# A change to a kernel

A Trainium2 kernel in Tile. Each change is traced through the code before it is run; then its result is given, and at the end why.

## The inputs

From the reference program:

~~~python
D_MODEL = 1024
BATCH = 1
SEQ = 1024
DEPTH = 1
EPS = 1e-6
POOL_WINDOWS = (2, 4, 8, 16)
N_POOL_GROUPS = len(POOL_WINDOWS)
POOL_WIDTH = D_MODEL // 2
POOL_GC = POOL_WIDTH // N_POOL_GROUPS
HEAD_DIM = 64
N_Q_HEADS = (D_MODEL // 2) // HEAD_DIM
N_KV_HEADS = 2
GROUP = N_Q_HEADS // N_KV_HEADS
ATTN_WIDTH = N_Q_HEADS * HEAD_DIM
KV_WIDTH = N_KV_HEADS * HEAD_DIM
WINDOW = 128
BLOCK = 128
NEG_INF = -1e30
ROPE_THETA = 500000.0
ROT_DIM = HEAD_DIM // 4
N_BRANCHES = 2
GATE_WIDTH = N_BRANCHES * D_MODEL
IN_SPLITS = (POOL_WIDTH, POOL_WIDTH + ATTN_WIDTH, POOL_WIDTH + ATTN_WIDTH + KV_WIDTH,
             POOL_WIDTH + ATTN_WIDTH + 2 * KV_WIDTH)
IN_WIDTH = POOL_WIDTH + ATTN_WIDTH + 2 * KV_WIDTH + GATE_WIDTH
D_FF = 4 * D_MODEL
kernel_name = "hybrid_pool_swa_sink_gated_block"
_drawn_inputs = setup_inputs
def setup_inputs(seed: int = 0) -> dict:
    key = jax.random.key(seed)
    ks = jax.random.split(key, 16)
    nrm = jax.random.normal
    f32 = jnp.float32
    def gain(k):
        return 1.0 + 0.1 * nrm(k, (DEPTH, D_MODEL), f32)
    return {
        "x": nrm(ks[0], (BATCH, SEQ, D_MODEL), f32),
        "g_mix_pre": gain(ks[1]),
        "w_in": nrm(ks[2], (DEPTH, D_MODEL, IN_WIDTH), f32) * D_MODEL ** -0.5,
        "b_in": 0.02 * nrm(ks[3], (DEPTH, IN_WIDTH), f32),
        "w_pool": nrm(ks[4], (DEPTH, N_POOL_GROUPS, POOL_GC, POOL_GC), f32) * POOL_GC ** -0.5,
        "pool_scale": 1.0 + 0.1 * nrm(ks[5], (DEPTH, POOL_WIDTH), f32),
        "attn_sinks": 0.5 * nrm(ks[6], (DEPTH, N_Q_HEADS), f32),
        "w_branch_pool": nrm(ks[7], (DEPTH, POOL_WIDTH, D_MODEL), f32) * POOL_WIDTH ** -0.5,
        "w_branch_attn": nrm(ks[8], (DEPTH, ATTN_WIDTH, D_MODEL), f32) * ATTN_WIDTH ** -0.5,
        "w_out": nrm(ks[9], (DEPTH, D_MODEL, D_MODEL), f32) * D_MODEL ** -0.5,
        "g_mix_post": gain(ks[10]),
        "g_mlp_pre": gain(ks[11]),
        "w_up": nrm(ks[12], (DEPTH, D_MODEL, D_FF), f32) * D_MODEL ** -0.5,
        "w_down": nrm(ks[13], (DEPTH, D_FF, D_MODEL), f32) * D_FF ** -0.5,
        "g_mlp_post": gain(ks[14]),
    }
def setup_inputs(seed=0):
    import zlib
    import numpy as np
    out = dict(_drawn_inputs(seed))
    spreads = {}
    factors = {'b_in': 3.3, 'attn_sinks': 8.0}
    for name, (base, spread) in spreads.items():
        noise = np.random.default_rng([zlib.crc32(name.encode()), seed]).standard_normal(out[name].shape)
        drawn = base * np.exp(spread * noise) if base else spread * noise
        out[name] = __import__('jax').numpy.asarray(drawn.astype(out[name].dtype))
    for name, factor in factors.items():
        out[name] = (out[name] * factor).astype(out[name].dtype)
    return out
~~~

## The kernel

This version passes the check below. Parts that the changes do not touch are left out, as marked.

~~~python
import numpy as np
from contextlib import ExitStack
import concourse.bass as bass
import concourse.tile as tile
from concourse import mybir
from concourse._compat import with_exitstack
F32 = mybir.dt.float32
F32R = mybir.dt.float32r
AF = mybir.ActivationFunctionType
ALU = mybir.AluOpType
AX = mybir.AxisListType
P = 128
S = 1024
D = 1024
NT = S // P
NK = D // P
EPS = 1e-6
NEG = -1e30
WINDOWS = (2, 4, 8, 16)
NH = 8
HD = 64
ROT = 16
THETA = 500000.0
F = 4096
NF = F // P
HEAD_ORDER = (0, 4, 1, 5, 2, 6, 3, 7)
PASSES = ((0, 0), (0, 1), (1, 0))
C_ID = 0
C_MASK = C_ID + P
C_COS = C_MASK + 2 * P
C_SIN = C_COS + NT * 8
C_CNT = C_SIN + NT * 8
C_N = C_CNT + 16
V_G = 0
V_BU = V_G + 8
V_BG = V_BU + 4
V_PS = V_BG + 16
V_ONE = V_PS + 4
V_N = V_ONE + 1
@with_exitstack
def block_kernel(ctx: ExitStack, tc, xt, x, consts, vecs, sinks, b_qkv, g_post, g_mlp, g_mlp_post,
# ... lines 42 to 44 left out
    cp = ctx.enter_context(tc.tile_pool(name="cp", bufs=1))
    bcp = ctx.enter_context(tc.tile_pool(name="bcp", bufs=2))
    st = ctx.enter_context(tc.tile_pool(name="st", bufs=3))
    wp = ctx.enter_context(tc.tile_pool(name="wp", bufs=6))
    sp = ctx.enter_context(tc.tile_pool(name="sp", bufs=3))
    psa_pool = tc.tile_pool(name="psa", bufs=1, space=bass.MemoryType.PSUM)
# ... lines 51 to 53 left out
    def nm(s):
        cnt[0] += 1
        return f"{s}_{cnt[0]}"
    def stage(shape):
        return st.tile([P] + shape, F32, tag="st", name=nm("st"))
    def wslot(shape):
        return wp.tile([P] + shape, F32R, tag="wh", name=nm("wh"))
    yp_pool = tc.tile_pool(name="yy", bufs=4, side="right")
    yy = yp_pool.__enter__()
    ga_ = ctx.enter_context(tc.tile_pool(name="ga", bufs=6))
    ap_pool = tc.tile_pool(name="ap", bufs=1)
    ap_ = ap_pool.__enter__()
    def at(tag, bufs, shape, dt=F32):
        return ap_.tile([P] + shape, dt, tag=tag, name=nm(tag), bufs=bufs)
    def bank(tag, shape=None):
        return psum["pool"].tile([P] + (shape or [512]), F32, tag=tag, name=nm(tag), bufs=psum["bufs"][tag])
    def small(n=8, tag="sm"):
        return sp.tile([P, n], F32, tag=tag, name=nm(tag))
    def flat(t):
        return t.rearrange("p a b -> p (a b)")
    def f32(ap):
        return ap.bitcast(F32)
    def split(hi, lo, src, eng=dve, first=None):
        if first is None:
            act.copy(hi, src)
        else:
            first.tensor_copy(hi, src)
        eng.tensor_tensor(lo, src, f32(hi), ALU.subtract)
# ... lines 82 to 96 left out
    ROOT_D = D ** -0.5
# ... lines 98 to 116 left out
    cst = cp.tile([P, C_N], F32, name="cst")
    vec = cp.tile([P, V_N], F32, name="vec")
    snk = cp.tile([P, NH], F32, name="snk")
    nsnk = cp.tile([P, NH], F32, name="nsnk")
    r1 = cp.tile([P, NT], F32, name="r1")
    eps = cp.tile([P, 1], F32, name="eps")
    zeros = cp.tile([P, P], F32R, name="zeros")
# ... lines 124 to 127 left out
    pad = sp.tile([P, 32], F32, name="pad", bufs=1)
# ... lines 129 to 135 left out
    def bcast(src, n):
        t = bcp.tile([P, 1024], F32, tag="bc", name=nm("bc"))
        nc.sync.dma_start(t[:, :n], src.unsqueeze(0).broadcast_to([P, n]))
        return t
    xpool = tc.tile_pool(name="xp", bufs=16, side="right", reuse_waits="tile")
    xp = xpool.__enter__()
    xs_ = []
    wq, wkv = [], []
    def mm_q(n, k, bq):
        for j, (xh, h) in enumerate(PASSES):
            pe.matmul(bq, xs_[k][n // 4][:, xh, n % 4 * P:(n % 4 + 1) * P], wq[k][:, h, :],
                      start=k == 0 and j == 0, stop=k == NK - 1 and j == 2)
    def bkv_of(n):
        return bkv[n // 2 * 2][:, n % 2, :] if n < 4 else bkv[n][:, 0, :]
    def mm_kv(n, k, joint=False):
        for j, (xh, h) in enumerate(PASSES):
            pe.matmul(bkv_of(n), xs_[k][n // 4][:, xh, n % 4 * P:(n % 4 + 1) * P],
                      wkv[k // 2][:, h, k % 2, :], start=k == 0 and j == 0 and not (joint and n % 2),
                      stop=k == NK - 1 and j == 2 and not (joint and n % 2 == 0))
# ... lines 155 to 160 left out
    def scaled(t, xs, gk, th, a, b):
        src = xs[:, th * 512 + a:th * 512 + b]
        act.activation(t[:, 0, a:b], src, AF.Identity, scale=gk)
        dve.scalar_tensor_tensor(t[:, 1, a:b], src, gk, f32(t[:, 0, a:b]), ALU.mult, ALU.subtract)
    later = []
    ssq = small()
    def square_row(n):
        t = at(*(("qkv", 3) if n % 2 == 0 else ("s4", 4)), [S])
        nc.sync.dma_start(t, x[n])
        act.activation(t, t, AF.Square, accum_out=ssq[:, n:n + 1])
    for k in range(NK):
# ... lines 172 to 189 left out
        halves_ = [xp.tile([P, 2, 512], F32R, tag="x", name=nm("x")) for _ in range(2)]
        gk = vec[:, V_G + k:V_G + k + 1]
        q = wslot([2, 512]) if k < 6 else ga_.tile([P, 2, 512], F32R, tag="ga", name=nm("wq"))
        if k % 2 == 0:
            wkv.append(ga_.tile([P, 2, 2, 256], F32R, tag="ga", name=nm("wkv")))
# ... lines 195 to 227 left out
    def tf_of(n):
        if n not in tfs:
            tfs[n] = flat(yy.tile([P, 2, 512], F32, tag="y", name=nm("tf"))) if n in (2, 3, 7) else at("qkv", 3, [1024])
        return tfs[n]
    def pre_q(n):
        dve.scalar_tensor_tensor(tf_of(n)[:, :512], bq[n], r1[:, n:n + 1], bq_b[:, :512], ALU.mult, ALU.add)
    def pre_kv(n):
        dve.scalar_tensor_tensor(tf_of(n)[:, 512:768], bkv_of(n), r1[:, n:n + 1], bq_b[:, 512:768], ALU.mult, ALU.add)
    def rotate(n):
        tf = tf_of(n)
        t = tf[:, :768].rearrange("p (h d) -> p h d", d=HD)
        c = cst[:, C_COS + 8 * n:C_COS + 8 * n + 8].unsqueeze(1).unsqueeze(1).broadcast_to([P, 10, 2, 8])
        s = cst[:, C_SIN + 8 * n:C_SIN + 8 * n + 8].unsqueeze(1).unsqueeze(1).broadcast_to([P, 10, 2, 8])
        rot = t[:, :10, :ROT].rearrange("p h (a b) -> p h a b", a=2)
        a = tf[:, 768:928].rearrange("p (h a b) -> p h a b", a=2, b=8)
        b = sp.tile([P, 10, 2, 8], F32, tag="rb", name=nm("rb"), bufs=1)
        eng = pool if n else dve
        eng.tensor_tensor(a, rot, c, ALU.mult)
        eng.tensor_tensor(b, rot, s, ALU.mult)
        eng.tensor_tensor(rot[:, :, 0, :], a[:, :, 0, :], b[:, :, 1, :], ALU.subtract)
        eng.tensor_tensor(rot[:, :, 1, :], a[:, :, 1, :], b[:, :, 0, :], ALU.add)
    vfs = {}
    def split_v(src, tag, bufs):
        t = at(tag, bufs, [6, HD], F32R)
        pool.memset(f32(t[:, ::5, :]), 0.0)
        split(t[:, 1::3, :], t[:, 2:4, :], src, pool, pool)
        return flat(t)
    def post_qkv(n):
        tf = tfs.pop(n)
        t = tf[:, :768].rearrange("p (h d) -> p h d", d=HD)
        bt, bk = bank("mm"), bank("mm")
        for m in range(4):
            pe.transpose(bt[:, m * P:(m + 1) * P], tf[:, m * P:(m + 1) * P], ident)
        pe.transpose(bk[:, :P], tf[:, 512:640], ident)
        qt = at("qt", 2, [2, 512], F32R)
        split(qt[:, 0, :], qt[:, 1, :], bt)
        ks = slice(n * P, (n + 1) * P)
        split(khi[:, ks], klo[:, ks], bk[:, :P])
        qts[n] = qt
        vf = at("vf", 3, [2, HD])
        pool.tensor_copy(vf, t[:, 10:12, :])
        vfs[n] = vf
        vs[n] = split_v(vf, "v", 4)
        if n:
            dv = at("df", 1, [2, HD])
            pool.tensor_tensor(dv, vf, vfs.pop(n - 1), ALU.subtract)
            dvs[n] = split_v(dv, "dv", 3)
    scores = {}
    SCALE = HD ** -0.5
    def wide(ap):
        return ap.unsqueeze(1).unsqueeze(1).broadcast_to([P, 2, 2, P])
    def score_all(n):
        for g in range(2):
            score(n, g)
# ... lines 282 to 299 left out
    def score_prev(n, g):
        s4, other = prev.pop((n, g))
        dve.copy_predicated(s4, wide(from_prev), other)
    def softmax_max(n):
        s8 = scores[n].rearrange("p a b k -> p (a b) k")
        nmx, es, den = (sp.tile([P, NH], F32, tag=t, name=nm(t)) for t in ("nmx", "es", "den"))
        dve.tensor_reduce(nmx, s8, AX.X, ALU.max)
        dve.scalar_tensor_tensor(nmx, nmx, -SCALE, nsnk, ALU.mult, ALU.min)
        dve.tensor_tensor(es, snk, nmx, ALU.add)
        soft[n] = s8, nmx, es, den
    def softmax_exp(n, heads):
        s8, nmx, es, den = soft[n]
        if heads[0] == 0:
            act.activation(es, es, AF.Exp)
        for h in heads:
            act.activation(s8[:, h], s8[:, h], AF.Exp, scale=SCALE, bias=nmx[:, h:h + 1], accum_out=den[:, h:h + 1])
    def softmax_scale(n):
        s8, nmx, es, den = soft.pop(n)
        dve.tensor_tensor(den, den, es, ALU.add)
        dve.reciprocal(den, den)
        dve.tensor_tensor(s8, s8, den.unsqueeze(2).broadcast_to([P, NH, P]), ALU.mult)
    probs = {}
    def attend_t(n):
        s8 = scores.pop(n)
        pt = [at("s4", 4, [NH, P], F32R) for _ in range(2)]
        bs = bank("sc", [2, 4, P])
        for kv in range(2):
            for m in range(4):
                pe.transpose(bs[:, kv, m], s8[:, kv, m], ident)
        for kv in range(2):
            split(*(t[:, 4 * kv:4 * kv + 4] for t in pt), bs[:, kv])
        probs[n] = pt, None
    def attend_own(n):
        if n:
            pt = probs[n][0]
            pc = [at("s4", 4, [NH, P], F32R) for _ in range(2)]
            for t, s in zip(pc, pt):
                dve.tensor_tensor(t, f32(s), own_t.unsqueeze(1).broadcast_to([P, NH, P]), ALU.mult)
            probs[n] = pt, pc
    WINDOW = ((HD, 0), (3 * HD, 4 * HD))
    def attend_v(n):
        pt, pc = probs.pop(n)
        yt = yy.tile([P, 2, 512], F32, tag="y", name=nm("yt"))
        vp = ((vs[n - 1], pt), (dvs[n], pc)) if n else ((vs[0], pt),)
        yb = bank("sc", [2, 512])
        mms = [(kv, v, p, ph) for v, p in vp for ph in range(2) for kv in range(2)]
        for j, (kv, v, p, ph) in enumerate(mms):
            c = WINDOW[kv][ph]
            pe.matmul(yb[:, kv], v[:, c:c + P], p[ph][:, 4 * kv:4 * kv + 4].rearrange("p i q -> p (i q)"),
                      start=j < 2, stop=j >= len(mms) - 2)
        act.copy(flat(yt), flat(yb))
        nc.sync.dma_start(y_dram[:, :, n * P:(n + 1) * P].rearrange("c p q -> p c q"),
                          flat(yt).rearrange("p (c q) -> p c q", q=P))
    rb = bcp.tile([P, 1024], F32, tag="bc", name="rb_all")
    def make_rb():
        row = z_dram[0][0]
        nc.sync.dma_start(row.rearrange("(n p) -> p n", p=P), r1)
        nc.sync.dma_start(rb, row.unsqueeze(0).broadcast_to([P, S]))
    def load_w(src, shape):
        ws = stage(shape)
        nc.sync.dma_start(ws, src)
        hi, lo = wslot(shape), wslot(shape)
        split(hi, lo, ws)
        return hi, lo
    def mm_fm(bs, whi, wlo, rhs, nk):
        for k in range(nk):
            for th in range(2):
                for hl in range(2):
                    pe.matmul(bs[th], whi[:, k, :], rhs(k, hl, th), start=k == 0 and hl == 0, stop=False)
            for th in range(2):
                pe.matmul(bs[th], wlo[:, k, :], rhs(k, 0, th), start=False, stop=k == nk - 1)
    def xr(k, hl, th):
        return xs_[k][th][:, hl, :]
    OPERAND = {1: "B11", 2: "B21", 3: "B22", 4: "T4", 5: "T1", 6: "T2", 7: "T3"}
    class Pairs:
        def __init__(self, src, big, result, close_first, close0, close1, close_third):
            self.src, self.big, self.result = src, big, result
            self.close_first, self.close0, self.close1 = close_first, close0, close1
            self.close_third = close_third
            self.chain, self.fifth, self.f1 = {}, {}, {}
            self.X = {n: [None] * 4 for n in OPERAND.values()}
            self.raw, self.w, self.sums, self.f0, self.b1 = {}, {}, {}, {}, {}
        def load(self, f, t=None):
            t = stage([NK, P]) if t is None else t
            nc.sync.dma_start(t, self.src[f])
            self.raw[f] = t
        def operand(self, p, i):
            r0, r1_ = self.raw[2 * p], self.raw.get(2 * p + 1)
            if i in (5, 6, 3):
                if p not in self.sums:
                    self.sums[p] = ga_.tile([P, 2, 4, P], F32, tag="ga", name=nm("ws"))
                    dve.tensor_tensor(self.sums[p][:, 0], r1_[:, :4], r1_[:, 4:], ALU.add)
                src, s2 = self.sums[p][:, 0], self.sums[p][:, 1]
                if i == 6:
                    dve.tensor_tensor(s2, src, r0[:, :4], ALU.subtract)
                    src = s2
                elif i == 3:
                    src = r0[:, 4:]
                    dve.tensor_tensor(src, src, s2, ALU.subtract)
            elif i == 7:
                src = r0[:, :4]
                dve.tensor_tensor(src, r0[:, :4], r1_[:, :4], ALU.subtract)
            else:
                src = r0[:, :4] if i == 1 else r0[:, 4:] if i == 2 else r1_[:, 4:]
            t = self.big([2, 4, P]) if i in (5, 6, 7) and p else wslot([2, 4, P])
            split(t[:, 0], t[:, 1], src)
            self.w[p, i] = t[:, 0], t[:, 1]
        def both(self, p, i, j, src, tile_):
            hi, lo = tile_([2, 4, P]), tile_([2, 4, P])
            split(hi, lo, src)
            self.w[p, i], self.w[p, j] = (hi[:, 0], lo[:, 0]), (hi[:, 1], lo[:, 1])
        def operands56(self, p, tile_=None):
            r0, r1_ = self.raw[2 * p], self.raw[2 * p + 1]
            t = self.sums[p] = ga_.tile([P, 2, 4, P], F32, tag="ga", name=nm("ws"))
            dve.tensor_tensor(t[:, 0], r1_[:, :4], r1_[:, 4:], ALU.add)
            dve.tensor_tensor(t[:, 1], t[:, 0], r0[:, :4], ALU.subtract)
            self.both(p, 5, 6, t, tile_ or self.big)
        def operands37(self, p, tile_=None):
            r0, r1_ = self.raw[2 * p], self.raw[2 * p + 1]
            t = self.sums.pop(p)
            dve.tensor_tensor(r0[:, 4:], r0[:, 4:], t[:, 1], ALU.subtract)
            dve.tensor_tensor(r0[:, :4], r0[:, :4], r1_[:, :4], ALU.subtract)
            self.both(p, 7, 3, r0.rearrange("p (a k) n -> p a k n", a=2), tile_ or self.big)
        def prepare(self, p):
            self.load(2 * p)
            self.operand(p, 1)
            self.operand(p, 2)
        def mm(self, b, p, i, kts=range(4), after=False):
            w, xo = self.w[p, i], self.X[OPERAND[i]]
            for kt in kts:
                for j, (wh, xh) in enumerate(PASSES):
                    x_ = xo[kt][xh] if isinstance(xo[kt], tuple) else xo[kt][:, xh, :]
                    pe.matmul(b, w[wh][:, kt, :], x_, start=not after and kt == 0 and j == 0,
                              stop=kt == 3 and j == 2, skip_group_check=after)
        def m1(self, p, b, f=None, chain=None):
            self.b1[p] = b
            self.mm(b, p, 1)
            self.f0[p] = self.result() if f is None else f
            if chain is None:
                act.copy(self.f0[p][:, 512:], b)
            else:
                self.start(p, chain, b)
        def start(self, p, b, src=None):
            act.copy(b, self.f0[p][:, 512:] if src is None else src)
            self.chain[p] = b
        def m6(self, p):
            b = self.chain[p]
            self.mm(b, p, 6, after=True)
            act.copy(self.f0[p][:, 512:], b)
        def m5(self, p, b):
            self.fifth[p] = b
            self.mm(b, p, 5)
        def m7(self, p, f1):
            b = self.chain[p]
            self.mm(b, p, 7, after=True)
            act.copy(f1[:, 512:], b)
            dve.tensor_tensor(f1[:, 512:], f1[:, 512:], self.fifth[p], ALU.add)
            self.f1[p] = f1
        def m4(self, p):
            b = self.chain.pop(p)
            self.mm(b, p, 4, after=True)
            self.close_third(2 * p + 1, self.f1.pop(p), b)
        def m3(self, p):
            f0, b = self.f0.pop(p), self.fifth.pop(p)
            u2 = f0[:, 512:]
            self.mm(b, p, 3, after=True)
            dve.tensor_tensor(u2, u2, b, ALU.add)
            self.close0(2 * p, f0)
        def m2(self, p):
            b = self.b1.pop(p)
            self.mm(b, p, 2, after=True)
            self.close_first(self.f0[p][:, :512], b)
        def rest(self, p, f1, b6, b7, b5, done=(), then=None, b4=None):
            f0 = self.f0.pop(p)
            u2 = f0[:, 512:]
            if 6 not in done:
                self.mm(b6, p, 6)
            dve.tensor_tensor(u2, u2, b6, ALU.add)
            if p in self.b1:
                self.f0[p] = f0
                self.m2(p)
            if 7 not in done:
                self.mm(b7, p, 7)
            v7 = f1[:, 512:] if b4 is None else f1[:, :512]
# ... lines 484 to 496 left out
            dve.tensor_tensor(u2, u2, b5, ALU.add)
            self.close0(2 * p, f0)
    wu, wb = {}, {}
    between, hurry, due = ([], []), [False], ([], [])
    def flush(todo):
        while todo:
            todo.pop(0)()
    def ar(shape):
        return ga_.tile([P] + shape, F32R, tag="ga", name=nm("ar"))
    def half(p, i):
        if i == 1:
            gt.f0[p] = ga_.tile([P, S], F32, tag="ga", name=nm("f0"))
        f, b = gt.f0[p], bank("mm")
        for kt in range(4):
            gt.mm(b, p, i, (kt,))
            if kt == 1:
                for th in range(2):
                    if hurry[0]:
                        due[th].append(lambda th=th: flush(between[th]))
                    else:
                        flush(between[th])
            yield 3 * 0.227
        act.copy(f[:, 512:] if i == 1 else f[:, :512], b)
        if i == 2:
            nc.sync.dma_start(f_spill(p), gt.f0.pop(p))
    def load_wb(gi):
        ws = stage([D])
        nc.sync.dma_start(ws, w_bp[gi])
        def parts():
            hi, lo = wb[gi] = wslot([D]), wslot([D])
            sc = vec[:, V_PS + gi:V_PS + gi + 1]
            act.activation(hi, ws, AF.Identity, scale=sc)
            dve.scalar_tensor_tensor(lo, ws, sc, f32(hi), ALU.mult, ALU.subtract)
        between[0].append(parts)
    def wb_mm(gi):
        whi, wlo = wb[gi]
        t = ga_.tile([P, D], F32, tag="ga", name=nm("wt"))
        bs = [bank("mm") for _ in range(2)]
        for dj, b in enumerate(bs):
            if dj:
                yield 3 * 0.227
            for j, (ph, w) in enumerate(((0, whi), (1, whi), (0, wlo))):
                pe.matmul(b, wpts[0][:, ph, gi, :], w[:, dj * 512:(dj + 1) * 512], start=j == 0, stop=j == 2)
        for dj, b in enumerate(bs):
            act.copy(t[:, dj * 512:(dj + 1) * 512], b)
        nc.sync.dma_start(wbp_dram[:, :, gi, :].rearrange("m c n -> c m n"), t.rearrange("c (m n) -> c m n", n=P))
        yield 3 * 0.227
    wpts = []
    spilled = (8, 9, 0, 1, 2, 3, 4, 5)
    def f_spill(p):
        return u_dram[2 * p - 16] if p > 7 else z_dram[2 * p]
    def others():
        for n in range(4, NT):
            bq[n] = bank("mm")
            for k in range(NK):
                mm_q(n, k, bq[n])
                if n == NT - 1 and k == 3:
                    flush(between[0])
                    flush(between[1])
                if k == NK - 1:
                    pre_q(n)
                yield 3 * 0.227
            if n == 5:
                gt.load(2 * spilled[0])
                between[0].append(lambda: gt.operand(spilled[0], 1))
            bkv[n] = bank("mm", [1, 256])
            for k in range(NK):
                mm_kv(n, k)
                if k == NK - 1:
                    pre_kv(n)
                    rotate(n)
                yield 3 * 0.12
        gt.load(2 * spilled[1])
        steps = [(p, i) for p in spilled for i in (1, 2)]
        for j, (p, i) in enumerate(steps):
            if j == 0:
                between[0].append(lambda: gt.operand(*steps[1]))
            if j + 2 < len(steps):
                between[0].append(lambda j=j: gt.operand(*steps[j + 2]))
            if i == 1 and p != spilled[0] and p != spilled[-1]:
                gt.load(2 * spilled[spilled.index(p) + 1])
            gi = 3 - j // 4
            if j % 4 == 1:
                load_wb(gi)
            yield from half(p, i)
            if j % 4 == 3:
                yield from wb_mm(gi)
    stream = others()
    owed = [0.0]
    def fill(t):
        owed[0] += t
        while owed[0] > 0:
            c = next(stream, None)
            if c is None:
                owed[0] = 0.0
                return
            owed[0] -= c
    def pool_in(gi, u, place):
        w = WINDOWS[gi]
        act.activation(u, u, AF.Identity, bias=vec[:, V_BU + gi:V_BU + gi + 1])
        src, step = u, 1
        while step < w:
            t = place()
            dve.tensor_tensor(t[:, step:], src[:, step:], src[:, :S - step], ALU.add)
            dve.tensor_copy(t[:, :step], src[:, :step])
            src, step = t, 2 * step
        dve.scalar_tensor_tensor(u[:, w - 1:], src[:, w - 1:], 1.0 / w, u[:, w - 1:], ALU.mult, ALU.subtract)
        dve.tensor_tensor(src[:, :w - 1], src[:, :w - 1], cst[:, C_CNT:C_CNT + w - 1], ALU.mult)
        dve.tensor_tensor(u[:, :w - 1], src[:, :w - 1], u[:, :w - 1], ALU.subtract)
    def y_place():
        return flat(yy.tile([P, 2, 512], F32, tag="y", name=nm("t")))
    def gate_first(f, b):
        act.copy(f, b)
    def gate_close(m, f):
        dve.tensor_tensor(f, f, rb, ALU.mult)
        if m >= 16:
            nc.sync.dma_start(u_dram[m - 16], f)
            return
        act.activation(f, f, AF.Sigmoid, bias=vec[:, V_BG + m:V_BG + m + 1])
        nc.scalar.dma_start(z_dram[m], f)
    def gate_close_third(m, f, b):
        act.copy(f[:, :512], b)
        gate_close(m, f)
    def gate_result():
        return flat(yy.tile([P, 2, 512], F32, tag="y", name=nm("z")))
    gt = Pairs([w_g[i] for i in range(16)] + [w_u[i] for i in range(4)], ar, gate_result, gate_first, gate_close,
               gate_close, gate_close_third)
    raw_x = {}
    def load_x(kt, place):
        for k in (kt, 4 + kt):
            t = place()
            nc.sync.dma_start(t, xt[k])
            raw_x.setdefault(kt, []).append(t)
    def build_gate(kt, place):
        ab = raw_x.pop(kt)
        act.activation(ab[0], ab[0], AF.Identity, scale=vec[:, V_G + kt:V_G + kt + 1])
        gb = vec[:, V_G + 4 + kt:V_G + 5 + kt]
        a0, a1, b0, b1 = (t[:, th * 512:(th + 1) * 512] for t in ab for th in range(2))
        dve.tensor_tensor(a0, a1, a0, ALU.subtract)
        dve.scalar_tensor_tensor(a1, b1, gb, a1, ALU.mult, ALU.subtract)
        dve.scalar_tensor_tensor(b1, b1, gb, a0, ALU.mult, ALU.subtract)
        dve.scalar_tensor_tensor(b0, b0, gb, b1, ALU.mult, ALU.subtract)
        for names, src in ((("T1", "T3"), ab[0]), (("T4", "T2"), ab[1])):
            hi, lo = place(), place()
            split(flat(hi), flat(lo), src)
            for i, n in enumerate(names):
                gt.X[n][kt] = hi[:, i, :], lo[:, i, :]
    for kt in range(4):
        for n, (k, th) in (("B11", (kt, 0)), ("B21", (4 + kt, 0)), ("B22", (4 + kt, 1))):
            gt.X[n][kt] = xs_[k][th]
    LOW, HIGH = range(4), range(4, 8)
    with tc.manual_schedule(engines={mybir.EngineType.PE, mybir.EngineType.DVE, mybir.EngineType.Activation}):
# ... lines 649 to 683 left out
        wpt = yy.tile([P, 2, 4, P], F32R, tag="y", name="wpt")
        split(wpt[:, 0], wpt[:, 1], wps)
        wpts.append(wpt)
        fill(3.7)
        for n in range(NT):
# ... lines 689 to 704 left out
            if n == 6:
                load_x(0, lambda: at("qkv", 3, [S]))
            hurry[0] = n < NT - 3
            fill(1.2 if n < NT - 1 else 0.0)
            hurry[0] = False
            if n + 2 < NT:
                score_all(n + 2)
                score_prev(n + 2, 0)
                score_prev(n + 2, 1)
            flush(due[1])
            fill({5: 2.0, 6: 2.6, 7: 0.0}.get(n, 0.6))
            if n + 3 < NT:
                post_qkv(n + 3)
            if n + 2 < NT:
                softmax_max(n + 2)
        fill(1e3)
        flush(between[0])
        flush(between[1])
        gt.prepare(6)
        gt.prepare(7)
        load_x(1, lambda: ga_.tile([P, S], F32, tag="ga", name=nm("xr")))
        build_gate(0, lambda: xp.tile([P, 2, 512], F32R, tag="x", name=nm("T")))
    ap_pool.__exit__(None, None, None)
    psa_pool.__exit__(None, None, None)
    psum["pool"] = ctx.enter_context(tc.tile_pool(name="ps", bufs=4, space=bass.MemoryType.PSUM,
                                                reuse_waits="tile"))
    psum["bufs"] = {"at": 4, "mm": 4}
    gp_pool = tc.tile_pool(name="gp", bufs=17, reuse_waits="tile")
    gp = gp_pool.__enter__()
    def g32(shape):
        return gp.tile([P] + shape, F32, tag="g", name=nm("g"))
    def gr(shape):
        return gp.tile([P] + shape, F32R, tag="g", name=nm("gr"))
    def g_place():
        return g32([S])
    def load_f0(p):
        f = gt.f0[p] = g32([S])
        nc.sync.dma_start(f, f_spill(p))
        nc.gpsimd.dma_start(f[:, :512], f_spill(p)[:, 512:], accum_op=ALU.add)
    def load_pair_of(p):
        gt.load(2 * p)
        gt.load(2 * p + 1, g32([NK, P]))
    third, late = {}, {}
    with tc.manual_schedule(engines={mybir.EngineType.PE, mybir.EngineType.DVE, mybir.EngineType.Activation,
                                     mybir.EngineType.SP}):
        gt.load(16)
        gt.load(17, g32([NK, P]))
        load_x(2, g_place)
        gt.load(18)
        gt.load(19, g32([NK, P]))
        gt.m1(6, bank("mm"))
        gt.m1(7, bank("mm"))
        build_gate(1, lambda: gr([2, 512]))
        load_x(3, lambda: ga_.tile([P, S], F32, tag="ga", name=nm("xr")))
        gt.m2(6)
        gt.m2(7)
        held = g32([2, 512])
        for p in (8, 9):
            gt.operands56(p, wslot)
            gt.operands37(p, ar)
            gt.operand(p, 4)
            b = bank("at")
            gt.mm(b, p, 3)
            act.copy(held[:, p - 8, :], b)
            third[p] = held[:, p - 8, :]
        late_banks = {(p, i): bank(t) for p, i, t in ((8, 6, "at"), (8, 7, "at"), (8, 5, "mm"), (8, 4, "mm"),
                                                      (9, 6, "mm"), (9, 7, "mm"), (9, 5, "at"), (9, 4, "at"))}
        load_f0(8)
        load_f0(9)
        for kt in range(4):
            if kt < 2:
                build_gate(kt + 2, lambda: gr([2, 512]))
            for (p, i), b in late_banks.items():
                gt.mm(b, p, i, (kt,))
        load_f0(0)
    for p in (8, 9):
        f0, f1 = gt.f0.pop(p), gate_result()
        u2, v7 = f0[:, 512:], f1[:, :512]
        b6, b7, b5, b4 = (late_banks[p, i] for i in (6, 7, 5, 4))
        dve.tensor_tensor(u2, u2, b6, ALU.add)
        dve.tensor_tensor(v7, u2, b7, ALU.add)
# ... lines 786 to 789 left out
        dve.tensor_tensor(u2, u2, third[p], ALU.add)
        gate_close(2 * p, f0)
    asp = [[None, None], [None, None]]
    def load_attn():
        for kh in range(2):
            for th in range(2):
                ws, wl = stage([2, 512]), stage([2, 512])
                for kv in range(2):
                    src = y_dram[4 * kv + 2 * kh:4 * kv + 2 * kh + 2, :, th * 512:(th + 1) * 512]
                    for i, t in enumerate((ws, wl)):
                        r = (kv + i) % 2 * HD
                        nc.sync.dma_start(t[kv * HD:(kv + 1) * HD], src[:, r:r + HD].rearrange("m p q -> p m q"))
                dve.tensor_tensor(ws, ws, wl, ALU.add)
                hi = xp.tile([P, 2, 512], F32R, tag="x", name=nm("yahi"))
                lo = xp.tile([P, 2, 512], F32R, tag="x", name=nm("yalo"))
                split(hi, lo, ws)
                asp[th][kh] = (hi, lo)
    for p in range(8):
        if p + 1 < 6:
            load_f0(p + 1)
        gt.load(2 * p)
        gt.load(2 * p + 1, g32([NK, P]))
        gt.operands56(p, ar)
        if p:
            gt.operand(p - 1, 4)
        gt.operands37(p, wslot)
        if p < 7:
            gt.start(p, bank("mm"))
            gt.m6(p)
        else:
            gt.operand(p, 4)
            b6 = bank("at")
            gt.mm(b6, p, 6)
# ... lines 823 to 830 left out
    def gate_load(m):
        t = g32([S])
        nc.sync.dma_start(t, z_dram[m])
        return t
    def branch(w, rhs, z):
        whi, wlo = load_w(w, [4, P])
        bs = [bank("mm"), bank("mm")]
        mm_fm(bs, whi, wlo, rhs, 4)
        for th in range(2):
            sl = slice(th * 512, (th + 1) * 512)
            dve.tensor_tensor(z[:, sl], z[:, sl], bs[th], ALU.mult)
        return z
    def pool_part(gi):
        u = yy.tile([P, S], F32, tag="y", name=nm("d"))
        nc.sync.dma_start(u, u_dram[gi])
        pool_in(gi, u, y_place)
        hi = xp.tile([P, S], F32R, tag="x", name=nm("yphi"))
        lo = xp.tile([P, S], F32R, tag="x", name=nm("yplo"))
        split(hi, lo, u)
        ysp[gi] = hi, lo
    ysp, za = {}, []
    for m in range(8):
        za.append(branch(w_ba[m], lambda k, hl, th: asp[th][k // 2][hl][:, k % 2, :], gate_load(8 + m)))
        if m in (2, 3, 5, 6):
            pool_part({2: 1, 3: 0, 5: 2, 6: 3}[m])
# ... lines 856 to 859 left out
    def parts(hi, lo):
        return hi, lo
    def flip(dst, src):
        act.activation(dst, src, AF.Identity, scale=-1.0)
    def split_half(tile_, src):
        t = tile_([2, 512])
        split(t[:, 0, :], t[:, 1, :], src)
        return t[:, 0, :], t[:, 1, :]
    def merged(m):
        zp = zm[m]
        first, second = zp[:, :512], zp[:, 512:]
        if m < 4:
            if m % 2 == 0:
                s3raw.append(ga_.tile([P, 2, 512], F32, tag="ga", name=nm("s3")))
            Am["A11"][m] = split_half(gr, first)
            dve.tensor_tensor(s3raw[m // 2][:, m % 2, :], first, second, ALU.subtract)
        else:
            k = m - 4
            s2, s1 = zm[k][:, :512], zm[k][:, 512:]
            Am["A12"][k] = split_half(ar, first)
            dve.tensor_tensor(s1, second, s1, ALU.subtract)
            dve.tensor_tensor(s2, s2, s1, ALU.add)
    def sum4(k):
        first = zm[4 + k][:, :512]
        dve.tensor_tensor(first, zm[k][:, :512], first, ALU.subtract)
    def wo_rows(c, h, j):
        return w_o[4 * h + 2 * c:4 * h + 2 * c + 2].rearrange("k p n -> p k n")[:, :, 512 * j:512 * j + 512]
    def wo_split(name, c, src, tile_):
        hi, lo = tile_(name + "h"), tile_(name + "l")
        split(hi, lo, flat(src))
        Wm.setdefault(name, [None] * 4)
        for i in range(2):
            Wm[name][2 * c + i] = hi[:, i * 512:(i + 1) * 512], lo[:, i * 512:(i + 1) * 512]
    def wo_raw(name, c, tile_):
        h, j = {"B11": (0, 0), "B12": (0, 1), "B21": (1, 0), "B22": (1, 1)}[name]
        t = tile_([2, 512])
        nc.sync.dma_start(t, wo_rows(c, h, j))
        return t
    def wo_add(t, name, c):
        h, j = {"B11": (0, 0), "B12": (0, 1), "B21": (1, 0), "B22": (1, 1)}[name]
        nc.gpsimd.dma_start(t, wo_rows(c, h, j), accum_op=ALU.add)
    def wo_early(name):
        return yy.tile([P, D], F32R, tag="y", name=nm(name))
    def wraw(shape):
        return wp.tile([P] + shape, F32, tag="wh", name=nm("qr"))
    nc.sync.dma_start(gm, g_mlp.rearrange("(k p) -> p k", p=P))
    gate_of, wraw_of, w_of, bs_of = {}, {}, {}, {}
    def bp_load(m):
        wraw_of[m] = stage([4, P])
        nc.sync.dma_start(wraw_of[m], wbp_dram[m])
    def bp_split(m):
        w_of[m] = wslot([4, P]), wslot([4, P])
        split(*w_of[m], wraw_of.pop(m))
    def bp_mul(m):
        zp = gate_of.pop(m)
        for th in range(2):
            sl = slice(th * 512, (th + 1) * 512)
            dve.tensor_tensor(zp[:, sl], zp[:, sl], bs_of[m][th], ALU.mult)
        dve.tensor_tensor(zp, zp, za[m], ALU.add)
        zm.append(zp)
    b11 = {}
    MANUAL = {mybir.EngineType.PE, mybir.EngineType.DVE, mybir.EngineType.Activation,
              mybir.EngineType.Pool}
    with tc.manual_schedule(engines=MANUAL):
# ... lines 924 to 930 left out
        for m in range(8):
# ... lines 932 to 935 left out
            bs_of[m] = bank("mm"), bank("mm")
            mm_fm(bs_of[m], *w_of[m], lambda k, hl, th: ysp[k][hl][:, th * 512:(th + 1) * 512], 4)
            if m:
                bp_mul(m - 1)
# ... lines 940 to 948 left out
    xqpool = tc.tile_pool(name="xq", bufs=4, side="right", reuse_waits="tile")
    xq = xqpool.__enter__()
    opool = tc.tile_pool(name="wo", bufs=12, side="right", reuse_waits="tile")
    wo = opool.__enter__()
    def wo_tile(name):
        return wo.tile([P, D], F32R, tag="wo", name=nm(name))
    gpost_b = bcast(g_post, D)
    junk_b = bcp.tile([P, D], F32, tag="bc", name="junk_b")
    b21 = [wo_raw("B21", c, stage) for c in range(2)]
    def mean_sq(src_halves, junk_halves):
        a = small(2, "sq")
        for i in range(2):
            act.activation(junk_halves[i], src_halves[i], AF.Square, scale=ROOT_D, accum_out=a[:, i:i + 1])
        b = small()[:, :1]
        dve.tensor_scalar(b, a[:, 0:1], EPS, None, ALU.add)
        r = small(1, "rr")
        rsqrt_sum(r, a[:, 1:2], b)
        return r
    def halves(t):
        return t[:, :512], t[:, 512:]
    hs = [None] * NT
    ct, sq2 = [None] * NT, [None] * NT
    def wo_mm(bs, a, w, after=False):
        for t in range(4):
            for k in range(4):
                for j, (ah, wh) in enumerate(PASSES):
                    pe.matmul(bs[t], Am[a][k][ah][:, t * P:(t + 1) * P], Wm[w][k][wh],
                              start=not after and k == 0 and j == 0, stop=k == 3 and j == 2, skip_group_check=after)
            yield t
    osq = sp.tile([P, 2, NT], F32, tag="osq", name="osq", bufs=1)
    nsq = sp.tile([P, NT], F32, tag="nsq", name="nsq", bufs=1)
    orr = sp.tile([P, NT], F32, tag="orr", name="orr", bufs=1)
    ort = sp.tile([P, 7, NT], F32, tag="ort", name="ort", bufs=1)
    def out_sq(n, h):
        act.activation(junk_b[:, :512], ct[n][:, h * 512:(h + 1) * 512], AF.Square, scale=ROOT_D,
                       accum_out=osq[:, h, n:n + 1])
    def root(ns):
        ms = ort[:, 1, ns]
        dve.scalar_tensor_tensor(ms, osq[:, 0, ns], EPS, osq[:, 1, ns], ALU.add, ALU.add)
        act.activation(ort[:, 0, ns], ms, AF.Sqrt)
    def invert(ns):
        s, ms, r, t = (ort[:, i, ns] for i in range(4))
        dve.reciprocal(r, s)
        dve.tensor_tensor(t, r, r, ALU.mult)
        dve.tensor_tensor(t, t, ms, ALU.mult)
        dve.tensor_tensor(r, r, r1[:, ns], ALU.mult)
        dve.tensor_scalar(t, t, -0.5, 1.5, ALU.mult, ALU.add)
        dve.tensor_tensor(orr[:, ns], r, t, ALU.mult)
    xres = {}
    def load_res(n):
        xres[n] = g32([D])
        nc.sync.dma_start(xres[n], x[n])
    def out_mul(n):
        dve.scalar_tensor_tensor(ct[n], ct[n], orr[:, n:n + 1], gpost_b, ALU.mult, ALU.mult)
    def out_add(n):
        dve.scalar_tensor_tensor(ct[n], xres.pop(n), r1[:, n:n + 1], ct[n], ALU.mult, ALU.add)
        nc.gpsimd.dma_start(x1_dram[n], ct[n])
        hs[n] = ct[n]
    raw = [None] * 4
    def tr_block(th, k):
        b = bank("at", [4, P])
        for i in range(4):
            pe.transpose(b[:, i, :], hs[4 * th + i][:, k * P:(k + 1) * P], ident)
        return flat(b)
    def build_first(kt, h):
        if h == 0:
            raw[kt] = g32([2, 512])
        b = tr_block(0, 4 * h + kt)
        t = gr([2, 512])
        g = gm[:, 4 * h + kt:4 * h + kt + 1]
        act.activation(t[:, 0, :], b, AF.Identity, scale=g)
        act.activation(raw[kt][:, h, :], b, AF.Identity, scale=g)
        dve.scalar_tensor_tensor(t[:, 1, :], b, g, f32(t[:, 0, :]), ALU.mult, ALU.subtract)
        X["B21" if h else "B11"][kt] = t
    def tr_second(kt):
        return tr_block(1, kt), tr_block(1, 4 + kt)
    def build_second(kt, b12, b22):
        tmp = ga_.tile([P, 2, 512], F32, tag="ga", name=nm("tt"))
# ... lines 1027 to 1032 left out
        dve.scalar_tensor_tensor(t3, b22, g2, t3, ALU.mult, ALU.subtract)
        t = ar([2, 512])
        act.activation(t[:, 0, :], b22, AF.Identity, scale=g2)
        dve.scalar_tensor_tensor(t[:, 1, :], b22, g2, f32(t[:, 0, :]), ALU.mult, ALU.subtract)
# ... lines 1037 to 1039 left out
    def both_splits(n1, n2, kt, src):
        hi, lo = (yy.tile([P, 2, 512], F32R, tag="y", name=nm(n1)) if kt == 0 else
                  fp.tile([P, 2, 512], F32R, tag="T", name=nm(n1)) for _ in range(2))
        split(flat(hi), flat(lo), flat(src))
        for i, n in enumerate((n1, n2)):
            X[n][kt] = hi[:, i, :], lo[:, i, :]
    def build_last(kt):
        both_splits("T1", "T4", kt, raw[kt])
    def up_close_first(f, b):
        act.activation(f, b, AF.Relu)
    f_odd = {}
    def up_close0(m, f):
        act.activation(f[:, 512:], f[:, 512:], AF.Relu)
        act.activation(f, f, AF.Square)
        def store():
            g = f_odd.pop(m + 1)
            t = g32([2, 512])
            s4 = (g32([S]) if m < 2 * NF0 else bcp.tile([P, S], F32, tag="bc", name=nm("s4")))[:, :512]
# ... lines 1058 to 1068 left out
    def flush():
        while stores:
            stores.pop()()
    def up_close1(m, f):
        act.activation(f, f, AF.Relu)
        up_square(m, f)
    def up_square(m, f):
        act.activation(f, f, AF.Square)
        f_odd[m] = f
        nc.scalar.dma_start(f_dram[m // 2][:, 2:4, :], f.rearrange("p (a b) -> p a b", b=512))
    def up_close_third(m, f, b):
        act.activation(f[:, :512], b, AF.Relu)
        act.activation(f[:, 512:], f[:, 512:], AF.Relu)
        up_square(m, f)
    def up_big(shape):
        return xq.tile([P] + shape, F32R, tag="x1", name=nm("wx"))
    up = Pairs(w_up, up_big, lambda: g32([S]), up_close_first, up_close0, up_close1, up_close_third)
    X = up.X
    with tc.manual_schedule(engines=MANUAL):
# ... lines 1088 to 1093 left out
        for t in wo_mm(bm, "A11", "B11"):
# ... lines 1095 to 1101 left out
            ct[4 + t] = xq.tile([P, D], F32, tag="x1", name=nm("c2"))
            act.copy(ct[4 + t][:, :512], bm[t])
        flip(gpost_b[:, 512:], gpost_b[:, 512:])
        def s12(k):
            hi, lo = gr([D]), gr([D])
            split(hi, lo, zm[k])
            Am["S2"][k] = hi[:, :512], lo[:, :512]
            Am["S1"][k] = hi[:, 512:], lo[:, 512:]
# ... lines 1110 to 1113 left out
        for t in wo_mm(bm, "A12", "B21", True):
            ct[t] = yy.tile([P, D], F32, tag="y", name=nm("c1"))
# ... lines 1116 to 1142 left out
    CORE = {mybir.EngineType.PE, mybir.EngineType.DVE, mybir.EngineType.Activation}
# ... lines 1144 to 1195 left out
    fpool = tc.tile_pool(name="fp", bufs=12, side="right", reuse_waits="tile")
    fp = fpool.__enter__()
    NP = NF // 2
    NF0 = 7
    A_OF = {1: 0, 7: 1, 2: 2, 4: 3, 5: 4, 6: 5, 3: 6}
    B_OF = {"B11": (0, 0), "B12": (0, 1), "B21": (1, 0), "B22": (1, 1)}
    NS = NF // 4
# ... lines 1203 to 1205 left out
    def f_block(c, s_):
        return f_rows[s_, c]
    def w_block(name, s_):
        h, dj = B_OF[name]
        return w_rows[s_, h][:, :, dj * 512:(dj + 1) * 512]
    def m1_late(p):
        up.m1(p, bank("mm"), bcp.tile([P, S], F32, tag="bc", name=nm("f0")) if p < 6 else None)
    def first_kt(kt):
        up.mm(b6, 0, 6, (kt,))
        up.mm(b7, 0, 7, (kt,))
# ... lines 1216 to 1256 left out
        for kt in range(4):
# ... lines 1258 to 1265 left out
        for kt in range(1, 4):
            first_kt(kt)
    def load_pair(p):
        up.load(2 * p)
        up.load(2 * p + 1, g32([NK, P]))
    load_pair(1)
    up.rest(0, ga_.tile([P, S], F32, tag="ga", name="f1_first"), b6, b7, bank("at"), done=(6, 7),
# ... lines 1273 to 1322 left out
    rpool = tc.tile_pool(name="rp", bufs=24, side="right", reuse_waits="tile")
    rp = rpool.__enter__()
    dl = ctx.enter_context(tc.tile_pool(name="dl", bufs=16, reuse_waits="tile"))
    def acc4(name):
        return [dl.tile([P, 512], F32, tag="acc", name=nm(name), bufs=16) for _ in range(4)]
    def raw_tile():
        return dl.tile([P, 2, 512], F32, tag="raw", name=nm("raw"), bufs=4)
    sq = sp.tile([P, 2, NT], F32, tag="fsq", name="fsq", bufs=1)
    rr = sp.tile([P, NT], F32, tag="frr", name="frr", bufs=1)
    junk = dl.tile([P, 512], F32, tag="junk", name="junk", bufs=1)
    res, xf = {}, {}
    def resident(name, s_):
        t = rp.tile([P, 2, 512], F32, tag="w", name=nm(name))
        nc.sync.dma_start(t, w_block(name, s_))
        res[name, s_] = t
    def streamed(name, s_):
        t = raw_tile()
        nc.sync.dma_start(t, w_block(name, s_))
        return t
    def operands(i, s_):
# ... lines 1343 to 1370 left out
        if i == PRODUCTS[-1] and s_ >= NS - 2:
            fo, wo_ = ([rp.tile([P, 2, 512], F32R, tag="w", name=nm("hold")) for _ in range(2)] for _ in range(2))
# ... lines 1373 to 1378 left out
    def down_mm(i, s_, bs, after, order, last=(NS - 1, 1)):
        for s2, k2, t in order:
            fo, wo_ = opers[i, s2]
            for j, (fh, wh) in enumerate(PASSES):
                pe.matmul(bs[t], fo[fh][:, k2, t * P:(t + 1) * P], wo_[wh][:, k2, :],
                          start=not after and s2 == 0 and k2 == 0 and j == 0,
                          stop=(s2, k2) == last[:2] and j == 2, skip_group_check=after)
    def fin_sq(n, dj, v):
        squared.append(act.activation(junk, v, AF.Square, scale=ROOT_D, accum_out=sq[:, dj, n:n + 1]))
    def fin_gain(dj, o, v):
        dve.tensor_tensor(o, v, gfin_b[:, dj * 512:(dj + 1) * 512], ALU.mult)
    def fin_half(n, dj, v):
        fin_sq(n, dj, v)
        fin_gain(dj, v, v)
    squared = []
    def read_x1(n, t):
        nc.sync.dma_start(flat(t), x1_dram[n])
        with tc.issue_after(squared[-1].ins):
            act.activation(flat(t), flat(t), AF.Identity, scale=ort[:, 4, n:n + 1])
        xf[n] = t
    def load_x1(n):
        read_x1(n, rp.tile([P, 2, 512], F32, tag="w", name=nm("xf")))
    def square_x1(n):
        t = flat(raw_tile())
        nc.sync.dma_start(t, x1_dram[n])
        act.activation(t, t, AF.Square, scale=ROOT_D, accum_out=nsq[:, n:n + 1])
    def scaled_eps():
        q = ort[:, 5, :]
        dve.reciprocal(ort[:, 4, :], r1)
        dve.tensor_tensor(q, r1, r1, ALU.mult)
        dve.scalar_tensor_tensor(q, q, EPS, nsq, ALU.mult, ALU.add)
        dve.scalar_tensor_tensor(ort[:, 6, :], q, EPS, q, ALU.mult, ALU.mult)
    def add_eps(ns, dj):
        dve.tensor_tensor(sq[:, dj, ns], sq[:, dj, ns], ort[:, 6, ns], ALU.add)
    def fin_out(n, hv):
        if n not in xf:
            read_x1(n, stage([2, 512]))
        for dj in (1, 0):
            o = xf[n][:, dj, :]
            dve.scalar_tensor_tensor(o, hv[dj][n % 4], rr[:, n:n + 1], o, ALU.mult, ALU.add)
            (nc.scalar if dj and n == NT - 1 else nc.sync).dma_start(out[n][:, dj * 512:(dj + 1) * 512], o)
# ... lines 1420 to 1449 left out
    PRODUCTS = (1, 5, 2, 3, 6, 7, 4)
    LATE = 3
    LATE_ORDER = ([(5, 0), (5, 1), (6, 0), (7, 0)], [(6, 1), (7, 1)], [(5, 2), (6, 2), (7, 2)],
                  [(4, 3), (5, 3), (6, 3), (7, 3)])
    steps = [(i, s_) for i in PRODUCTS for s_ in range(NS)]
    u, v, c11, c12 = acc4("u"), acc4("v"), acc4("c11"), acc4("c12")
    banks = {}
    AHEAD = 2
# ... lines 1458 to 1532 left out
    def fm(w, nm_):
        kk = w.shape[0] // P
        return c(w.reshape(kk, P, nm_, P).transpose(2, 1, 0, 3))
# ... lines 1536 to 1572 left out
def kernel(**inputs):
# ... lines 1574 to 1577 left out
    for name, arr in _layout(inputs):
        arrays[f"in_{name}_dram"] = np.ascontiguousarray(arr)
        args.append(nc.dram_tensor(f"in_{name}_dram", arr.shape, F32, kind="ExternalInput").ap())
    x1 = nc.dram_tensor("x1_dram", (NT, P, D), F32, kind="Internal").ap()
    spill = nc.dram_tensor("spill_dram", (28, P, S), F32, kind="Internal").ap()
    wbp = nc.dram_tensor("wbp_dram", (8, P, 4, P), F32, kind="Internal").ap()
    fd = nc.dram_tensor("f_dram", (NF // 2, P, 7, 512), F32, kind="Internal").ap()
    out = nc.dram_tensor("out_0_dram", (NT, P, D), F32, kind="ExternalOutput").ap()
# ... lines 1586 to 1590 left out
~~~

## The check

Each version is built for the chip and then run in the instruction-level simulator with its race detector on. The run must end, and the outputs must be finite and agree with the reference within bounds. A version can fail by a data race, a semaphore race, a deadlock, NaN or inf, wrong values, a read of memory that it has not written, or a refusal by the build. The simulator fills memory that was never written with NaN and refuses most reads of bytes that still belong to an earlier tile. Tile gives a tile its slot at its first write; tiles of one tag take their slots in the order in which the code first writes them, while other ready work may be reordered; a deadlock over slots is found when the kernel is built. The race detector takes semaphore waits and drains, with what follows from them, as order. Queue order serves between TensorE's matmuls and transposes, except in the row-tile case below; on another engine it does not order a compute instruction's write after an earlier compute instruction's read, whatever the distance. It also counts as data races, when nothing orders them, two engines on one PSUM bank and 32-partition quadrant, reads included; two matmuls from different row tiles of one tiling mode into one bank and quadrant; and two Pool instructions in which different Q7 cores both read or both write the same 16 partitions, the cores being counted from each operand's start partition. A wait on an engine's compute instruction covers its earlier compute instructions. Most reads of SBUF or PSUM bytes last written under another tensor's name are refused, padding included.

## Change 1, to the kernel above

~~~diff
--- before.py
+++ after.py
@@ -567,14 +567,13 @@
                     rotate(n)
                 yield 3 * 0.12
         gt.load(2 * spilled[1])
-        steps = [(p, i) for p in spilled for i in (1, 2)]
-        for j, (p, i) in enumerate(steps):
+        steps = [(p, i) for p in spilled + (6, 7) for i in (1, 2)]
+        for j, (p, i) in enumerate(steps[:16]):
             if j == 0:
                 between[0].append(lambda: gt.operand(*steps[1]))
-            if j + 2 < len(steps):
-                between[0].append(lambda j=j: gt.operand(*steps[j + 2]))
-            if i == 1 and p != spilled[0] and p != spilled[-1]:
-                gt.load(2 * spilled[spilled.index(p) + 1])
+            between[0].append(lambda j=j: gt.operand(*steps[j + 2]))
+            if i == 1 and p != spilled[0]:
+                gt.load(2 * steps[j + 2][0])
             gi = 3 - j // 4
             if j % 4 == 1:
                 load_wb(gi)
@@ -717,13 +716,14 @@
                 post_qkv(n + 3)
             if n + 2 < NT:
                 softmax_max(n + 2)
+        build_gate(0, lambda: xp.tile([P, 2, 512], F32R, tag="x", name=nm("T")))
         fill(1e3)
         flush(between[0])
         flush(between[1])
-        gt.prepare(6)
         gt.prepare(7)
-        load_x(1, lambda: ga_.tile([P, S], F32, tag="ga", name=nm("xr")))
-        build_gate(0, lambda: xp.tile([P, 2, 512], F32R, tag="x", name=nm("T")))
+        gt.load(16)
+        gt.load(17, yy.tile([P, NK, P], F32, tag="y", name="r17"))
+        gt.load(18)
     ap_pool.__exit__(None, None, None)
     psa_pool.__exit__(None, None, None)
     psum["pool"] = ctx.enter_context(tc.tile_pool(name="ps", bufs=4, space=bass.MemoryType.PSUM,
@@ -740,31 +740,31 @@
     def load_f0(p):
         f = gt.f0[p] = g32([S])
         nc.sync.dma_start(f, f_spill(p))
-        nc.gpsimd.dma_start(f[:, :512], f_spill(p)[:, 512:], accum_op=ALU.add)
+        if p not in (6, 7):
+            nc.gpsimd.dma_start(f[:, :512], f_spill(p)[:, 512:], accum_op=ALU.add)
     def load_pair_of(p):
         gt.load(2 * p)
         gt.load(2 * p + 1, g32([NK, P]))
     third, late = {}, {}
     with tc.manual_schedule(engines={mybir.EngineType.PE, mybir.EngineType.DVE, mybir.EngineType.Activation,
                                      mybir.EngineType.SP}):
-        gt.load(16)
-        gt.load(17, g32([NK, P]))
+        gt.load(19, g32([NK, P]))
+        load_x(1, lambda: flat(yy.tile([P, 2, 512], F32, tag="y", name=nm("xr"))))
         load_x(2, g_place)
-        gt.load(18)
-        gt.load(19, g32([NK, P]))
-        gt.m1(6, bank("mm"))
-        gt.m1(7, bank("mm"))
-        build_gate(1, lambda: gr([2, 512]))
-        load_x(3, lambda: ga_.tile([P, S], F32, tag="ga", name=nm("xr")))
-        gt.m2(6)
-        gt.m2(7)
+        gt.m1(6, bank("mm"), ga_.tile([P, S], F32, tag="ga", name=nm("f0")))
+        gt.m1(7, bank("mm"), ga_.tile([P, S], F32, tag="ga", name=nm("f0")))
+        gt.operands56(8, wslot)
+        gt.operands37(8, wslot)
+        for p in (6, 7):
+            gt.m2(p)
+            nc.sync.dma_start(f_spill(p), gt.f0.pop(p))
         held = g32([2, 512])
+        gt.operands56(9, ar)
+        gt.operands37(9, ar)
         for p in (8, 9):
-            gt.operands56(p, wslot)
-            gt.operands37(p, ar)
-            gt.operand(p, 4)
             b = bank("at")
             gt.mm(b, p, 3)
+            gt.operand(p, 4)
             act.copy(held[:, p - 8, :], b)
             third[p] = held[:, p - 8, :]
         late_banks = {(p, i): bank(t) for p, i, t in ((8, 6, "at"), (8, 7, "at"), (8, 5, "mm"), (8, 4, "mm"),
@@ -772,8 +772,10 @@
         load_f0(8)
         load_f0(9)
         for kt in range(4):
-            if kt < 2:
-                build_gate(kt + 2, lambda: gr([2, 512]))
+            if kt < 3:
+                build_gate(kt + 1, lambda: gr([2, 512]))
+            if kt == 0:
+                load_x(3, lambda: flat(yy.tile([P, 2, 512], F32, tag="y", name=nm("xr"))))
             for (p, i), b in late_banks.items():
                 gt.mm(b, p, i, (kt,))
         load_f0(0)
@@ -805,7 +807,7 @@
                 split(hi, lo, ws)
                 asp[th][kh] = (hi, lo)
     for p in range(8):
-        if p + 1 < 6:
+        if p + 1 < 8:
             load_f0(p + 1)
         gt.load(2 * p)
         gt.load(2 * p + 1, g32([NK, P]))
~~~

### Trace

1. The diff, hunk by hunk.
 - `others()`: `steps` gains (6,1), (6,2), (7,1), (7,2), of which the loop runs 16. Its lookahead now reaches (6,2), and `load(12)` joins it (tags "st", "wh").
 - End of block one: `build_gate(0)` moves before `fill(1e3)`. `prepare(6)` and `load_x(1)` leave; loads 16, 17 (into a "y" tile) and 18 come in.
 - `load_f0`: no accumulating DMA for p = 6, 7.
 - Block two: x1 is loaded into "y"; f0 of 6 and 7 go into "ga" and are stored to `f_spill`. Pair 8's operands move before the m2 calls, all into "wh"; pair 9's go into "ga".
 - kt loop: `build_gate(kt + 1)` for kt < 3, and `load_x(3)` at kt = 0 into "y".
 - Main loop: `load_f0(p + 1)` up to 7.

2. Indices of the stream. `spilled` has 8 pairs, so `steps[:16]` is the old list and `steps[j + 2]` goes to 17 of 20. At j=2, p=9, `steps[4]` is (0,1), giving `load(0)` as before. At j=14, p=5, `steps[16]` is (6,1), giving `load(12)`. The lambda for (6,1) is appended before that load is called but runs at kt == 1 inside `half`, after it. (6,2) is flushed in j=15's half. So `w[6,1]` and `w[6,2]` exist before `m1(6)`, as `prepare(6)` provided.

3. Stage slots (3). Sequence: load(10) at j=12, wb(0) at j=13, load(12) at j=14, then 14, 16, 18. load(12) takes load(8)'s slot, last read by operand (4,2) at j=11. load(14) takes load(10)'s, last read in half 13; load(16) takes wb(0)'s, read in half 13; load(18) takes load(12)'s, read by operand (6,2) in half 15. Every reader precedes.

4. "wh" slots (6). Sequence: (4,1), (4,2), (5,1), (5,2), wb hi, wb lo, (6,1), (6,2), (7,1), (7,2). (6,1) is written in half 14 and needs (4,1), read in half 12; (6,2) needs (4,2), read in half 13; pair 7 needs pair 5, read in halves 14 and 15. Then `operands56(8, wslot)` needs two: the wb pair, read by the last `wb_mm`. `operands37(8, wslot)` needs two more before `gt.m2(p)` is written. Can that lock? (6,1) and (7,1) are finished by the m1 calls. Even if (6,2) were chosen, ACT would wait for PE's m2(6), whose inputs are `w[6,2]` and a bank already copied by m1; nothing there waits on a later ACT instruction. After m2(7) two slots remain for (8,4) and (9,4): 4 + 2 = 6. No cycle.

5. "ga" slots (6). After the stream the old tiles end in copies and DMAs. New order: f0(6), f0(7), sums 8, sums 9, two from `operands56(9, ar)`: six. The two from `operands37(9, ar)` need releases: sums 8 is done after `operands37(8)`, and the f0 tiles go at `nc.sync.dma_start(f_spill(p), gt.f0.pop(p))`. SP is in manual order there; ahead of those stores stand load(19) and x1, x2, which wait only for earlier work. The stores wait for m2's ACT copies, which stand before pair 9's operands. Closed.

6. "y" slots (4). r17 is `[P, NK, P]` F32, 4096 bytes, the size of the other "y" tiles. Then two for x1: three live, one free. x3 needs two: the second comes from r17 (last read by `operand(8, 4)`, src `r1_[:, 4:]`) or from x1, both read by the end of `build_gate(1)`, which stands before `load_x(3)`. SP's earlier `load_f0(8)` and `load_f0(9)` use "g". The following `gate_result()` pair waits on x3's or other read tiles. No cycle.

7. `build_gate(0)` before `fill(1e3)`. Its four tiles in "x" (16 slots, all taken by `xs_`) need four releases. Which `xs_` tiles are dead? B11, B21 and B22 hold `xs_[kt][0]`, `xs_[4+kt][0]`, `xs_[4+kt][1]`; free are `xs_[0..3][1]`, exactly four. Their readers `mm_q` and `mm_kv` for n ≥ 4 must be past: `post_qkv(7)` runs at n=4 and pops `tfs[7]`, so the stream is beyond n=7's matmuls. The remaining halves read only operands 1 and 2, that is B11 and B21. x0 was loaded at n == 6. Closed.

8. Values of f0(6), f0(7). In `half`, column half 1 holds M1 and half 0 holds M2 alone, hence the accumulating DMA. In `m1`/`m2`, the bank keeps M1, `mm(b, p, 2, after=True)` adds M2, and `close_first` writes M1+M2 to `[:, :512]`. The skipped accumulate for 6 and 7 is therefore required. `m1` copies M1 into `[:, 512:]`; all 1024 columns are written before the store. `b1` is popped by m2, so `if p in self.b1` in `rest` does not run it again.

9. DRAM places. `f_spill(6)` is z_dram[12], `f_spill(7)` z_dram[14]; the spilled ones use u_dram[0], [2] and z_dram[0..10] even. z_dram[12] is next written by `gate_close(12, f)`, where f is the tile loaded from it, so the write follows the load by data. `load_f0(6)` in iteration 5 and `load_f0(7)` in iteration 6 precede their `gt.start` and `gt.mm(b6, p, 6)`. Store to load is a tracked dependence.

10. PSUM. m1 takes two "mm" banks, the p = 8, 9 products two "at" banks; `late_banks` takes four of each. The two "mm" banks are freed by m2's copies, the two "at" banks by the copies to `held`, all earlier in code order. The m2 matmuls carry no start and add where m1's first matmul and its successors set the written-bits, the accumulation rule of the Trainium skill's PSUM page. No second group enters those banks between.

11. Operands and order for 8 and 9. `operands37` needs `sums` from `operands56`: paired for each. `operands37` changes only r0, and `operand(p, 4)` reads r1_, so its move after `mm(b, p, 3)` is harmless. raw[17] and raw[18] come from block one, raw[19] from block two's first line.

12. kt loop. kt=0 builds 1, uses 0; kt=1 builds 2 (x2 loaded earlier), uses 1; kt=2 builds 3 (x3 loaded at kt=0), uses 2; kt=3 uses 3. "g" use: load(19) 1, x2 2, held 1, f0(8), f0(9), f0(0) 3, T tiles 6: 13 of 17. In the main loop six T tiles, two f0 and two odd raw tiles make ten before unseen users.

13. Lines 689 to 704, 786 to 789, 823 to 830 and `rest`'s tail are left out; nothing printed there conflicts. The riskiest access is the wh reuse by `operands37(8, wslot)` before m2, closed by PE's m1, m2 order needing nothing later from ACT. The forecast is a pass, with residual risk in slot allocation at the build.

Verdict before the run: it passes the check (chance of passing: 85 in 100).

### Result

The version passed the check.

## Why change 1 passed

A near version deadlocked:

~~~text
DeadlockException: Deadlock detected!
Tile st_409_2466 (needed by I-2467, InstDMACopy from kernel.py::384) is waiting for a slot of tag 'st' of pool 'st' (bufs=3); all of that tag's slots are held by st_333_1983, st_386_2305, st_397_2368.
Tile ar_353_2084 (needed by I-2086, InstTensorTensor from kernel.py::81) is waiting for a slot of tag 'ga' of pool 'ga' (bufs=6); all of that tag's slots are held by ar_352_2083, ws_351_2080, xr_335_1998, xr_336_2000, xr_339_2006, xr_340_2008.
If the tiles on a line above must be live at the same time, raise bufs= for their tag or give some of them another tag.
  line 1585, in kernel: with tile.TileContext(nc) as tc:
~~~

From that version to this one:

~~~diff
--- before.py
+++ after.py
@@ -741,5 +741,6 @@
         f = gt.f0[p] = g32([S])
         nc.sync.dma_start(f, f_spill(p))
-        nc.gpsimd.dma_start(f[:, :512], f_spill(p)[:, 512:], accum_op=ALU.add)
+        if p not in (6, 7):
+            nc.gpsimd.dma_start(f[:, :512], f_spill(p)[:, 512:], accum_op=ALU.add)
     def load_pair_of(p):
         gt.load(2 * p)
@@ -749,13 +750,13 @@
                                      mybir.EngineType.SP}):
         gt.load(19, g32([NK, P]))
-        load_x(1, lambda: ga_.tile([P, S], F32, tag="ga", name=nm("xr")))
+        load_x(1, lambda: flat(yy.tile([P, 2, 512], F32, tag="y", name=nm("xr"))))
         load_x(2, g_place)
-        load_x(3, lambda: ga_.tile([P, S], F32, tag="ga", name=nm("xr")))
-        gt.m1(6, bank("mm"), g32([S]))
-        gt.m1(7, bank("mm"), g32([S]))
+        gt.m1(6, bank("mm"), ga_.tile([P, S], F32, tag="ga", name=nm("f0")))
+        gt.m1(7, bank("mm"), ga_.tile([P, S], F32, tag="ga", name=nm("f0")))
         gt.operands56(8, wslot)
         gt.operands37(8, wslot)
-        gt.m2(6)
-        gt.m2(7)
+        for p in (6, 7):
+            gt.m2(p)
+            nc.sync.dma_start(f_spill(p), gt.f0.pop(p))
         held = g32([2, 512])
         gt.operands56(9, ar)
@@ -774,4 +775,6 @@
             if kt < 3:
                 build_gate(kt + 1, lambda: gr([2, 512]))
+            if kt == 0:
+                load_x(3, lambda: flat(yy.tile([P, 2, 512], F32, tag="y", name=nm("xr"))))
             for (p, i), b in late_banks.items():
                 gt.mm(b, p, i, (kt,))
@@ -805,5 +808,5 @@
                 asp[th][kh] = (hi, lo)
     for p in range(8):
-        if p + 1 < 6:
+        if p + 1 < 8:
             load_f0(p + 1)
         gt.load(2 * p)
~~~

The tightest place is tag "ga" (6 slots) around `gt.operands56(9, ar)`. In the near version `load_x(1)` and `load_x(3)` both placed their tiles there. The message lists the holders: four `xr` tiles, `ws_351` and `ar_352`. `ar_353` is needed by an `InstTensorTensor` from `split`, that is, the lo half of `operands56(9, ar)`.

The `xr` tiles are released only by `build_gate(1)` and `build_gate(3)`, which the kt loop writes after those operands, and DVE is under manual order. So the subtraction waits for readers behind it. The `st_409` line is likely downstream; the message does not tie it to a cause.

In the passing version `load_x(1)` goes to "y", and `load_x(3)` goes there too, after `build_gate(1)`. "ga" then takes f0(6), f0(7), sums 8, sums 9 and the two `operands56(9, ar)` tiles: six. The two tiles of `operands37(9, ar)` reuse slots whose last readers stand earlier: sums 8 ends in `operands37(8, wslot)`, and each f0 ends in `nc.sync.dma_start(f_spill(p), gt.f0.pop(p))`.

The deciding rule, that a slot is reusable only after its tile's last reader and that, when no other slot of the tag can come free, such a reader must not stand behind the waiter in an engine's manual order, comes from the code and the message.

On a chip. No chip run of this version is shown, and a pass in the simulator leaves that open.

The trace in hindsight. Step 5 decided it, counting six "ga" tiles and their releases; step 6 covers the move to "y".

Step 12 is false: "T tiles 6: 13 of 17". `build_gate` places four tiles, as step 7 itself counts, so `build_gate(1)` to `build_gate(3)` make 12. All listed tiles sum to 19, but x2 and load(19) are read out before the end, leaving 12 + held + three f0 = 16 of 17. "six T tiles" in the main loop is likewise 12, and its "ten" becomes 16.

Step 7's "beyond n=7's matmuls" does not follow from the pop alone, which needs only `pre_q(7)`; it holds because `post_qkv(7)` also reads `tf[:, 512:640]`, which `pre_kv(7)` writes, in a kernel that passes. Step 1 is loose about pairs 8 and 9: `gt.operand(p, 4)` of both stays after the m2 calls and goes into "wh", as step 4 counts. Step 13 named some of the left-out lines. The pass settles slot allocation and the spill of pairs 6 and 7 in the simulator.

To carry over. When a change moves prefetched tiles or operands between tags in a manually ordered block, list each tag's live tiles at every first write and check that the reader freeing the needed slot stands before that write in the code.
